# A change to a kernel

A Trainium2 kernel in Tile. Each change is traced through the code before it is run; then its result is given, and at the end why.

## The inputs

From the reference program:

~~~python
D_MODEL = 1024
BATCH = 1
SEQ = 1024
DEPTH = 1
DN_HEADS = 8
DN_DK = 128
DN_DV = 128
DN_CONV = 4
DN_CHUNK = 64
DIL_GROUPS = ((128, 1), (512, 4), (2048, 16))
DIL_HEADS = 4
DIL_DH = 128
ATT_BLOCK = 128
NORM_EPS = 1e-6
N_DIL = len(DIL_GROUPS)
DN_QK_W = DN_HEADS * DN_DK
DN_V_W = DN_HEADS * DN_DV
DIL_W = DIL_HEADS * DIL_DH
PROJ_SIZES = (DN_QK_W, DN_QK_W, DN_V_W, DN_V_W, DN_HEADS, DN_HEADS,
              N_DIL * DIL_W, N_DIL * DIL_W, N_DIL * DIL_W, DIL_W, D_MODEL, D_MODEL)
PROJ_W = sum(PROJ_SIZES)
kernel_name = "hybrid_deltanet_dilated_alibi_block"
_drawn_inputs = setup_inputs
def setup_inputs(seed: int = 0) -> dict:
    key = jax.random.key(seed)
    ks = jax.random.split(key, 12)
    f32 = jnp.float32
    x = jax.random.normal(ks[0], (BATCH, SEQ, D_MODEL), f32)
    norm_w = 1.0 + 0.01 * jax.random.normal(ks[1], (DEPTH, D_MODEL), f32)
    w_in = jax.random.normal(ks[2], (DEPTH, D_MODEL, PROJ_W), f32) * D_MODEL ** -0.5
    conv_w = jax.random.normal(ks[3], (DEPTH, DN_CONV, 2 * DN_QK_W + DN_V_W), f32) * DN_CONV ** -0.5
    a_log = jnp.log(jax.random.uniform(ks[4], (DEPTH, DN_HEADS), f32, 1.0, 16.0))
    dt = jnp.exp(jax.random.uniform(ks[5], (DEPTH, DN_HEADS), f32, np.log(1e-3), np.log(1e-1)))
    dt_bias = dt + jnp.log(-jnp.expm1(-dt))
    dn_norm_w = 1.0 + 0.01 * jax.random.normal(ks[6], (DEPTH, DN_DV), f32)
    w_o_dn = jax.random.normal(ks[7], (DEPTH, DN_V_W, D_MODEL), f32) * DN_V_W ** -0.5
    w_o_dil = jax.random.normal(ks[8], (DEPTH, DIL_W, D_MODEL), f32) * DIL_W ** -0.5
    w_out = jax.random.normal(ks[9], (DEPTH, D_MODEL, D_MODEL), f32) * D_MODEL ** -0.5
    final_norm_w = 1.0 + 0.01 * jax.random.normal(ks[10], (D_MODEL,), f32)
    return {"x": x, "norm_w": norm_w, "w_in": w_in, "conv_w": conv_w, "a_log": a_log,
            "dt_bias": dt_bias, "dn_norm_w": dn_norm_w, "w_o_dn": w_o_dn, "w_o_dil": w_o_dil,
            "w_out": w_out, "final_norm_w": final_norm_w}
def setup_inputs(seed=0):
    import zlib
    import numpy as np
    out = dict(_drawn_inputs(seed))
    spreads = {}
    factors = {'norm_w': 8.0, 'dn_norm_w': 8.0, 'final_norm_w': 5.84}
    for name, (base, spread) in spreads.items():
        noise = np.random.default_rng([zlib.crc32(name.encode()), seed]).standard_normal(out[name].shape)
        drawn = base * np.exp(spread * noise) if base else spread * noise
        out[name] = __import__('jax').numpy.asarray(drawn.astype(out[name].dtype))
    for name, factor in factors.items():
        out[name] = (out[name] * factor).astype(out[name].dtype)
    return out
~~~

## The kernel

This version passes the check below. Parts that the changes do not touch are left out, as marked.

~~~python
import math
from contextlib import ExitStack, contextmanager, nullcontext
import concourse.bass as bass
import concourse.tile as tile
from concourse import mybir
from concourse._compat import with_exitstack
from concourse.masks import make_identity
F32 = mybir.dt.float32
F32R = mybir.dt.float32r
AF = mybir.ActivationFunctionType
OP = mybir.AluOpType
PSUM = bass.MemoryType.PSUM
DRAM = bass.MemoryType.DRAM
S = 1024
D = 1024
EPS = 1e-6
NEG = 1e30
OFF = {"qa": 0, "ka": 1024, "va": 2048, "za": 3072, "ba": 4096, "qb": 4112, "kb": 5648,
       "vb": 7184, "zb": 8720, "ga": 9232, "gb": 10256}
PW = 11280
NH = 8
DIL = ((128, 1), (512, 4), (2048, 16))
AH = 4
AOPS = ("A11", "A12", "A22", "S1", "S2", "S3", "S4")
@with_exitstack
def hybrid_block(ctx: ExitStack, tc: tile.TileContext, x, norm_w, w_in, conv_w, a_log, dt_bias,
                 dn_norm_w, w_o_dn, w_o_dil, w_out, final_norm_w, out):
    nc = tc.nc
    V, A, G, T = nc.vector, nc.scalar, nc.gpsimd, nc.tensor
    consts = ctx.enter_context(tc.tile_pool(name="consts", bufs=1))
    aop_pool = ctx.enter_context(tc.tile_pool(name="aops", bufs=1))
    wp = ctx.enter_context(tc.tile_pool(name="wp", bufs=2))
    dp = ctx.enter_context(tc.tile_pool(name="dp", bufs=5))
    ps = ctx.enter_context(tc.tile_pool(name="ps", bufs=1, space=PSUM))
    dr = ctx.enter_context(tc.tile_pool(name="dr", bufs=1, space=DRAM))
    def pst(tag, bufs=1):
        return ps.tile([128, 512], F32, name="p_" + tag, tag=tag, bufs=bufs)
    def bc(ap, shape):
        return ap.to_broadcast(shape)
    pro = ExitStack()
    hp = pro.enter_context(tc.tile_pool(name="hp", bufs=1))
    def idv(p):
        return p
    def d4():
        return dp.tile([128, 1028], F32, name="d4", tag="d4")
    marks = {}
    @contextmanager
    def band(level):
        saved = tc.cur_priority
        tc.cur_priority = marks.get(level, level * 1000000)
        yield
        marks[level] = tc.cur_priority
        tc.cur_priority = saved
    @contextmanager
    def later(n):
        saved = tc.cur_priority
        tc.cur_priority = saved + n
        yield
        tc.cur_priority = saved
    rows = hp.tile([128, 128], F32, name="rows")
    nwr = hp.tile([1, S], F32, name="nwr")
    xts = []
    def load_x(t):
        xt = aop_pool.tile([128, S], F32, name=f"{('A22', 'S4')[t // 4]}{'HL'[t // 2 % 2]}{t % 2}")
        nc.sync.dma_start(xt, x[0, t * 128:(t + 1) * 128, :])
        xts.append(xt)
    with band(-4):
        V.memset(rows, 0.0)
        for t in range(4):
# ... lines 70 to 72 left out
    ident = consts.tile([128, 128], F32, name="ident")
    neghalf = consts.tile([128, 8], F32, name="neghalf")
    with band(-4):
        make_identity(nc, ident)
        G.memset(neghalf, -0.5)
    ORDER = (("a", "A11", "B11"), ("b", "S2", "T2"), ("a", "A12", "B21"), ("b", "S3", "T3"),
             ("c", "S1", "T1"), ("b", "A22", "T4"), ("c", "S4", "B22"))
    ORDER_LATE = (ORDER[0], ("o", "A12", "B21")) + (ORDER[1],) + ORDER[3:]
    ORDER_LEAD = (ORDER[0], ORDER[2]) + (ORDER[4], ORDER[1], ORDER[3]) + ORDER[5:]
    last_add = [None]
    def gemm_unit(*args, **kw):
        for _ in gemm_steps(*args, **kw):
            pass
    def gemm_steps(ops, raw, nk, dest, after, mid=None, late=False, third=None, ahead=0, lead=None):
        kh = nk // 2
        ko = range(kh)
        b11, b12, b21, b22 = raw(0, 0), raw(1, 0), raw(0, 1), raw(1, 1)
        src = {"B11": b11, "B12": b12, "B21": b21, "B22": b22}
        banks = {}
        seen = dict.fromkeys("abco", 0)
        d = {}
        def add(cb, half, bank):
            dst, vw = d[cb, half]
            last_add[0] = V.tensor_tensor(dst, vw(banks[bank]), dst, OP.add)
        def split(v, first=False):
            eng = G if first else V
            if first:
                wh, wl = (v.rearrange("p (k c) -> p k c", k=4) for v in lead["first"].pop(0))
            else:
                wh = wp.tile([128, 4, 128], F32R, name="wh", tag="wh", bufs=3)
                wl = wp.tile([128, 4, 128], F32R, name="wl", tag="wl", bufs=2)
            A.activation(wh[:, :kh], v, AF.Copy)
            i = eng.tensor_tensor(wl[:, :kh], v, wh[:, :kh].bitcast(F32), OP.subtract)
            if third and seen["b"] == 1:
                with tc.issue_after(i.ins):
                    third()
            return wh, wl
        eng = V if late else G
        t2 = lead["t2"] if lead else wp.tile([128, 4, 128], F32, name="t2", bufs=1)[:, :kh]
        early = [split(b11), split(b21)] if late else []
        def first_sums():
            e = lead["eng"] if lead else eng
            e.tensor_tensor(b12, b22, b12, OP.subtract)
            e.tensor_tensor(t2, b12, b11, OP.add)
            src["T3"], src["T2"] = b12, t2
        if not lead:
            first_sums()
        order = lead["order"] if lead else ORDER_LATE if late else ORDER
        def stationary(p):
            bn = order[p][2]
            if lead and p == 2:
                first_sums()
            if bn == ("T1" if lead else "T3"):
                (lead["eng"] if lead else G).tensor_tensor(b11, b22, t2, OP.subtract)
                G.tensor_tensor(b21, b21, t2, OP.subtract)
                src["T1"], src["T4"] = b11, b21
            return early.pop(0) if early else split(src[bn], lead and lead["first"])
        ready = [stationary(p) for p in range(2 if lead else ahead)]
        if lead:
# ... lines 132 to 134 left out
        for p, (bank, an, bn) in enumerate(order):
            if p + ahead < len(order) and not (lead and p < 2):
                ready.append(stationary(p + ahead))
            wh, wl = ready.pop(0)
            if seen[bank] == 0:
                banks[bank] = pst(lead["bank"][bank] if lead else "o" if bank == "o" else "g" + bank)
            pt = banks[bank]
            new = seen[bank] == 0
# ... lines 143 to 147 left out
            for n, (w, k, m) in enumerate(prods):
                T.matmul(pt, w[:, k], m, start=new and n == 0, stop=n == len(prods) - 1,
                         skip_group_check=not new)
                if ahead and n % 3 == 2 and not (lead and n == len(prods) - 1):
                    yield
            key = (bank, seen[bank])
# ... lines 154 to 156 left out
            elif key == ("b", 1):
                dst, vw = d[1, 0] = dest(1, 0)
                V.tensor_tensor(dst, vw(pt), vw(p1) if vp1 is idv else p1, OP.add)
                if mid:
                    mid()
            elif key == ("o", 1):
                dst, vw = d[0, 0] = dest(0, 0)
                V.tensor_tensor(dst, vw(pt), vw(p1) if vp1 is idv else p1, OP.add)
                after(0, 0)
            elif key == ("a", 2):
                dst, vw = d[0, 0] = dest(0, 0)
                A.activation(dst, vw(pt), AF.Copy)
                after(0, 0)
            elif key == ("b", 2):
                dst, vw = d[1, 1] = dest(1, 1)
                V.tensor_tensor(dst, vw(pt), vw(p1) if vp1 is idv else p1, OP.add)
            if key == (("b", 2) if lead else ("c", 1)):
                add(1, 1, "c")
                after(1, 1)
            elif key == ("b", 3):
                add(0, 1, "b")
                after(0, 1)
            elif key == ("c", 2):
                add(1, 0, "c")
                after(1, 0)
            if lead:
                yield
    weights = [None]
    def raw_tile():
        return wp.tile([128, 4, 128], F32, name="raw", tag="raw", bufs=6)
    def w_raw(w2d, c0, c1, nk, get=raw_tile, which=((0, 0), (1, 1), (1, 0), (0, 1)), tl=None):
        kh = nk // 2
        tl = {} if tl is None else tl
        for i, hf in which:
            tl[i, hf] = get()
            c = (c0, c1)[i]
            weights[0] = nc.sync.dma_start(tl[i, hf][:, :kh], w2d[hf * kh * 128:(hf + 1) * kh * 128, c:c + 128]
                                           .rearrange("(k p) c -> p k c", p=128))
        return lambda cb, hf: tl[cb, hf][:, :kh]
    w2 = w_in[0]
    def powneg(dst, src, n):
        G.tensor_tensor(dst, src, neghalf[:, :n], OP.pow)
    beta = consts.tile([128, NH, 8], F32, name="beta")
    gc = consts.tile([128, NH, 8], F32, name="gc")
    egc = consts.tile([128, NH, 8], F32, name="egc")
    egl = consts.tile([128, NH, 8], F32, name="egl")
    eglc = consts.tile([128, NH, 8], F32, name="eglc")
    gcr_d, egcr_d = (dr.tile([NH, S], F32, name=n) for n in ("gcr_d", "egcr_d"))
    dec_d, decq_d = ([dr.tile([128, 8, 128], F32, name=f"{n}{i}") for i in range(NH)] for n in ("dec", "decq"))
    order = ctx.enter_context(ExitStack())
    order.enter_context(tc.manual_schedule(engines={mybir.EngineType.PE}))
    lead_cols = [OFF["qb"], OFF["kb"]], [OFF["vb"], OFF["qb"] + 512]
    lead_tl = {}, {}
    def hp_raw():
        return hp.tile([128, 4, 128], F32, name="raw1", tag="raw1", bufs=4)
    def lead_raw(u, which):
        return w_raw(w2, *lead_cols[u], 8, (raw_tile, hp_raw)[u], which, lead_tl[u])
    alog_b = consts.tile([128, NH], F32, name="alog_b")
    dtb_b = consts.tile([128, NH], F32, name="dtb_b")
    wba = hp.tile([128, 8, 16], F32, name="wba")
    with band(-4):
        for p in ((0, 0), (0, 1)):
            for u in range(2):
# ... lines 220 to 230 left out
    ones = hp.tile([1, 128], F32, name="ones")
    V.memset(ones, 1.0)
    nwb = [pst("gb"), pst("gc")]
    for i, p in enumerate(nwb):
        T.matmul(p, ones, nwr[:, i * 512:(i + 1) * 512], start=True, stop=True)
    hops = {}
    s1, s2 = ([hp.tile([128, 512], F32, name=f"s{n}{t}") for t in range(4)] for n in "12")
    NAT = {"A11": lambda t: xts[t][:, :512], "A12": lambda t: xts[t][:, 512:], "S1": lambda t: s1[t],
# ... lines 239 to 241 left out
    def normed_rows(t):
        xt = xts[t]
        junk = aop_pool.tile([128, S], F32, name=f"S1{'HL'[t % 2]}0")
        st = hp.tile([128, 2], F32, name="xst", bufs=8)
        with band(-3):
            A.activation(junk, xt, AF.Square, accum_out=st[:, 0:1])
            G.tensor_scalar(st[:, 1:2], st[:, 0:1], 1.0 / D, EPS, OP.mult, OP.add)
            powneg(st[:, 0:1], st[:, 1:2], 1)
        rs[t] = st[:, 0:1]
    def scaled_rows(t, i):
        v = xts[t][:, i * 512:(i + 1) * 512]
        V.scalar_tensor_tensor(v, v, rs[t], nwb[i], OP.mult, OP.mult)
    banks4 = {}
    def turn(n, j, ts=range(4)):
        for t in ts:
            T.transpose(banks4[n, j][:, t * 128:(t + 1) * 128], NAT[n](t)[:, j * 128:(j + 1) * 128], ident)
    def turned_bank(n, j):
        banks4[n, j] = pst(("w", "ch")[j % 2], 2)
    def parts(n, j):
        if j % 2 == 0:
            hops.setdefault(n, [])
            banks4[n] = [aop_pool.tile([128, 2, 512], F32R, name=f"{n}{p}{j // 2}") for p in "HL"]
        h_t, l_t = (v[:, j % 2] for v in banks4[n])
        A.activation(h_t, banks4[n, j], AF.Copy)
        V.tensor_tensor(l_t, banks4[n, j], h_t.bitcast(F32), OP.subtract)
        hops[n].append((h_t, l_t))
    def part_of_rows(n, j):
        turned_bank(n, j)
        turn(n, j)
        parts(n, j)
    with band(-2):
        for t in range(4):
            normed_rows(t)
# ... lines 275 to 283 left out
    more = hp.tile([128, 2, 512], F32R, name="more")
    def lead_stream(units):
        def begin(u):
            b, r = units[u][0], lead_raws[u]
            return gemm_steps(hops, r, 8, lambda cb, hf: b[cb][1](hf), lambda cb, hf: b[cb][2](hf), ahead=1,
                              lead=lead[u])
        lead = [{"t2": hp.tile([128, 4, 128], F32, name="lt2", bufs=2), "order": o, "bank": dict(zip("abc", p)), "eng": e, "first": [
            [t[:, j] for j in range(2)] for t in (aop_pool.tile([128, 2, 512], F32R, name=f"S3{n}{i}") for i in range(2))]
            + ([[more[:, j] for j in range(2)]] if n == "L" else [])}
                for n, o, p, e in (("H", ORDER_LEAD, ("ga", "gb", "gc"), G), ("L", ORDER_LEAD, ("o", "o", "ga"), G))]
        COLS = ((), (0,), (1,), (2, 3))
        def product(u, n=None):
            for i in range(4):
                next(g[u])
                if n:
                    for j in COLS[i]:
                        part_of_rows(n, j)
                yield
        def second_half(t):
            with band(-1):
                normed_rows(t)
                scaled_rows(t, 0)
                scaled_rows(t, 1)
                V.tensor_tensor(s1[t - 4], NAT["S3"](t - 4), NAT["A22"](t - 4), OP.add)
        def sum_s2():
            with band(-3):
                for t in range(4):
                    (V if t > 1 else G).tensor_tensor(s2[t], s1[t], NAT["A11"](t), OP.subtract)
        def sum_s3():
            for t in range(4):
                V.tensor_tensor(NAT["S3"](t), NAT["A11"](t), NAT["S3"](t), OP.subtract)
        def sum_s4():
            for t in range(4):
                V.tensor_tensor(NAT["S4"](t), NAT["A12"](t), NAT["S2"](t), OP.subtract)
# ... lines 318 to 335 left out
        sum_s4()
        for n in ("A22", "S4", None):
            yield from product(1)
            yield from product(0, n)
        yield from product(1)
    ngc = consts.tile([128, NH, 8], F32, name="ngc")
    colp = consts.tile([128, 128], F32, name="colp")
    dnw = colp[:, 96:97]
    def cw(tap, blk):
        return colp[:, tap * 24 + blk:tap * 24 + blk + 1]
    def beta_decay():
        tri = hp.tile([128, 128], F32, name="tri")
        G.memset(tri, 1.0)
        G.affine_select(tri, tri, pattern=[[1, 128]], base=0, channel_multiplier=-1,
                        compare_op=OP.is_ge, fill=0.0)
        lastrow = hp.tile([128, 128], F32, name="lastrow")
        G.memset(lastrow, 1.0)
        G.affine_select(lastrow, lastrow, pattern=[[0, 128]], base=-127, channel_multiplier=1,
                        compare_op=OP.is_ge, fill=0.0)
        wst = hp.tile([128, 12, 32], F32R, name="wst")
        wdf = hp.tile([128, 12, 16], F32, name="wdf")
# ... lines 357 to 360 left out
        bas = dp.tile([128, 1028], F32, name="d4", tag="d4")[:32, :S]
        yield
        for hf, pairs in enumerate(((("A11", 0), ("A12", 4)), (("S1", 0), ("A22", 8)))):
            pba = pst("ch", 2)
            n = 0
            for an, w0 in pairs:
# ... lines 367 to 371 left out
            yield
        pbt = pst("w", 2)
        for t in range(8):
            T.transpose(pbt[:, t * 32:(t + 1) * 32], bas[:, t * 128:(t + 1) * 128], ident[:32, :32])
        pv3 = pbt[:, :256].rearrange("p (c s) -> p c s", s=32)
        ba = hp.tile([128, 8, 16], F32, name="ba")
# ... lines 378 to 380 left out
        g_t = {n: hp.tile([128, NH, 8], F32, name="g_" + n) for n in ("u", "e", "m", "l", "d", "r")}
        V.tensor_tensor(g_t["u"], ba[:, :, 8:16].rearrange("p c h -> p h c"),
                        bc(dtb_b[:, :, None], [128, NH, 8]), OP.add)
        V.tensor_scalar(g_t["m"], g_t["u"], 0.0, None, OP.max)
        V.tensor_scalar(g_t["d"], g_t["u"], -1.0, None, OP.mult)
        V.tensor_tensor(g_t["d"], g_t["d"], g_t["u"], OP.min)
        A.activation(g_t["e"], g_t["d"], AF.Exp)
        ea = hp.tile([128, NH], F32, name="ea")
        A.activation(ea, alog_b, AF.Exp)
        V.tensor_scalar(g_t["u"], g_t["e"], 1.0, None, OP.add)
        A.activation(g_t["l"], g_t["u"], AF.Ln)
        V.tensor_scalar(g_t["d"], g_t["u"], -1.0, None, OP.add)
        V.tensor_tensor(g_t["d"], g_t["e"], g_t["d"], OP.subtract)
        V.reciprocal(g_t["r"], g_t["u"])
# ... lines 395 to 406 left out
        gl = hp.tile([128, 64], F32, name="gl")
# ... lines 408 to 413 left out
        for src, dst in ((gcf, gcr_d), (egc.rearrange("p h c -> p (h c)"), egcr_d)):
# ... lines 415 to 417 left out
            gcr = hp.tile([64, 128], F32, name="gcr", bufs=2)
# ... lines 419 to 423 left out
    oB_d = [dr.tile([128, S], F32, name=f"oB{i}") for i in range(AH)]
    oA_d = [dr.tile([128, S], F32, name=f"oA{i}") for i in range(NH)]
    sg_d = {n: [dr.tile([128, S], F32, name=f"s{n}{i}") for i in range(8)] for n in ("a", "b")}
    def perm(g, ap):
        d = DIL[g][1]
        return ap if d == 1 else ap.rearrange("p (l r) -> p r l", r=d)
    def proj_unit(b0, b1):
        raw = w_raw(w2, b0[0], b1[0], 8)
        bb = (b0, b1)
        gemm_unit(hops, raw, 8, lambda cb, hf: bb[cb][1](hf), lambda cb, hf: bb[cb][2](hf))
    def att_dest(g, t):
        d = DIL[g][1]
        def dest(hf):
            if d == 1:
                return t[:, hf * 512:(hf + 1) * 512], idv
            n = 512 // d
            o = t[:, :S].rearrange("p (r l) -> p r l", r=d)[:, :, hf * n:(hf + 1) * n]
            return o, lambda p: perm(g, p)
        return dest
    def nop(hf):
        pass
    def silu_after(t):
        def f(hf):
            A.activation(t[:, hf * 512:(hf + 1) * 512], t[:, hf * 512:(hf + 1) * 512], AF.Silu)
        return f
    SC = 128.0 ** -0.5
    def attention(g, hh, t, st, nums):
        q, k, v = (t[n, g] for n in "qkv")
        num = ap_.tile([128, S], F32, name="num", bufs=3)
# ... lines 453 to 458 left out
        bias = ap_.tile([128, 256], F32, name="bias", bufs=2)
        G.tensor_scalar(bias[:, :kw], dist_b if banded else dist_2, coef, None, OP.mult)
        vt = ap_.tile([128, 8, 128], F32, name="vt", bufs=1)
        for hf in range(2):
# ... lines 463 to 467 left out
            yield
        blocks = [{} for _ in range(8)]
        def span(m):
            return 256 if banded and (m > 0 if g == 0 else m % 2 == 1) else 128
        def scores(m):
            n = span(m)
            pk = pst("ch", 2)
            T.matmul(pk[:, :n], q[:, m * 128:(m + 1) * 128], k[:, (m + 1) * 128 - n:(m + 1) * 128],
                     start=True, stop=True)
            sm = blocks[m]["sm"] = ap_.tile([128, 256], F32, name="sm")
            c_m, c_d = g * 16 + m, g * 16 + 8 + m
            V.tensor_tensor_reduce(sm[:, :n], pk[:, :n], bias[:, kw - n:kw], -SC, 1e38, OP.add, OP.min,
                                   st[:, c_m:c_m + 1])
            last_exp[0] = A.activation(sm[:, :n], sm[:, :n], AF.Exp, scale=-1.0, bias=st[:, c_m:c_m + 1],
                         accum_out=st[:, c_d:c_d + 1])
        def turned(m):
            n, sm = span(m), blocks[m]["sm"]
            pt = pst("w", 2)
            for i in range(n // 128):
                T.transpose(pt[:, i * 128:(i + 1) * 128], sm[:, i * 128:(i + 1) * 128], ident)
            pT = blocks[m]["pT"] = ap_.tile([128, 256], F32, name="pT")
            V.tensor_copy(pT[:, :n], pt[:, :n])
        def weighted(m):
            n, pT, j = span(m), blocks[m]["pT"], m % 4
            if j == 0:
                blocks[0]["po"] = pst("o")
            po = blocks[0]["po"]
            for i in range(n // 128):
                T.matmul(po[:, j * 128:(j + 1) * 128], vt[:, m + 1 - n // 128 + i],
                         pT[:, i * 128:(i + 1) * 128], start=i == 0, stop=i == n // 128 - 1)
            if j == 3:
                V.tensor_copy(num[:, (m - 3) * 128:(m + 1) * 128], po)
# ... lines 500 to 504 left out
    def merge(hh, st, nums, t):
        zs = t["z", 0]
        pt = pst("w", 2)
        T.transpose(pt[:48, :128], st, ident)
        sr = ap_.tile([48, 128], F32, name="sr", bufs=1)
        V.tensor_copy(sr, pt[:48, :128])
        s_d = dr.tile([3, 2, S], F32, name="s_d", tag="s_d", bufs=2)
        nc.sync.dma_start(s_d.rearrange("g k (m t) -> (g k m) t", t=128), sr)
        cm = ap_.tile([64, 2, 3, 16], F32, name="cm", bufs=1)
# ... lines 514 to 518 left out
        nm = ap_.tile([64, 16], F32, name="nm", bufs=1)
        yield
        def nat(v, g):
            return v.rearrange("p (r s) -> p s r", s=4) if g == 1 else v.rearrange("p (s r) -> p s r", r=4)
# ... lines 523 to 533 left out
        w_d = dr.tile([3, S], F32, name="w_d", tag="w_d", bufs=2)
# ... lines 535 to 539 left out
        for g in range(3):
            wb = ap_.tile([128, S], F32, name="wb", bufs=2)
# ... lines 542 to 551 left out
        nc.sync.dma_start(oB_d[hh], zs[:, :S])
    last_exp = [None]
    def decays(h):
        def row(c):
            r = ap_.tile([128, 2, 128], F32, name="dr", bufs=2)
            nc.sync.dma_start(r.rearrange("p c t -> p (c t)"),
                              gcr_d[h:h + 1, c * 128:(c + 2) * 128].to_broadcast([128, 256]))
            return r
        nxt = row(0)
        for c in range(0, 8, 2):
            yield
            r, e = nxt, ap_.tile([128, 2, 128], F32, name="de", bufs=2)
            if c < 6:
                nxt = row(c + 2)
            with tc.issue_after(last_exp[0].ins):
                for i in range(2):
                    A.activation(e[:, i], r[:, i], AF.Abs, bias=ngc[:, h, c + i:c + i + 1])
# ... lines 569 to 573 left out
    zsp_d = [dr.tile([128, S], F32, name=f"zsp{i}") for i in range(NH)]
    def dn_unit(h, pair, t):
        def dest(n):
            o = 0 if n == "z" else 3
            def f(hf):
                if n not in t:
                    t[n] = d4()
                    if n != "z":
                        V.memset(t[n][:, 0:3], 0.0)
                return t[n][:, o + hf * 512:o + (hf + 1) * 512], idv
            return f
        def z_after(hf):
            v = t["z"][:, hf * 512:(hf + 1) * 512]
            A.activation(v, v, AF.Silu)
            nc.sync.dma_start(zsp_d[h][:, hf * 512:(hf + 1) * 512], v)
# ... lines 589 to 593 left out
            def dest(hf, s=s):
                if not s:
                    s.append(d4())
                return s[0][:, hf * 512:(hf + 1) * 512], idv
            def af(hf, s=s, n=n, j=i + e):
                v = s[0][:, hf * 512:(hf + 1) * 512]
                A.activation(v, v, AF.Sigmoid)
                nc.sync.dma_start(sg_d[n][j][:, hf * 512:(hf + 1) * 512], v)
# ... lines 602 to 606 left out
    def merged_at(i, hf):
        return merged[i // 4][:, hf * 4:hf * 4 + 4, i % 4]
    def tok4(v):
        return v.rearrange("p (b t) -> p b t", t=128)
    def ya_pair(i):
        def block(e):
            t = ya[i]
            def dest(hf):
                if e not in t:
                    t[e] = d4()[:, :S]
                return t[e][:, hs[hf]], idv
            def gated(hf):
                V.tensor_tensor(merged_at(i + e, hf), tok4(t[e][:, hs[hf]]), tok4(t["sg", e][:, hs[hf]]), OP.mult)
            return (i + e) * 128, dest, gated
        return [block(e) for e in range(2)]
    def att_unit(hh, t, pair):
        def spec(n, g):
            def dest(hf):
                if (n, g) not in t:
                    t[n, g] = d4() if n in "qk" or n + str(g) == "v0" and hh == 0 else ap_.tile([128, S], F32, name="av", bufs=3)
                return att_dest(g, t[n, g])(hf)
            def after(hf):
                if n == "z":
                    silu_after(t[n, g])(hf)
            return OFF[n + "b"] + g * 512 + hh * 128, dest, after
        return [spec(*p) for p in pair]
    def att_head(hh, t):
        st = ap_.tile([128, 48], F32, name="st", bufs=2)
        nums = []
        return [attention(g, hh, t, st, nums) for g in range(3)] + [merge(hh, st, nums, t)]
    def unit_stream(units):
        def begin(u):
            b, w2d, ops = u
            raw = w_raw(w2d, b[0][0], b[1][0], 8)
            return gemm_steps(ops, raw, 8, lambda cb, hf: b[cb][1](hf), lambda cb, hf: b[cb][2](hf), ahead=1)
        def phase(i):
            return 0 if i < 5 * AH else 1 if i < len(units) - 4 else 2
# ... lines 644 to 651 left out
                        next(nxt)
                next(cur)
                yield
            for _ in cur:
                pass
    ATT00, ATT0, ATT1, ATT2 = (2.2, 3.13), (2.139, 3.1), (3.042, 4.541), (5.111, 5.892)
    MERGE, DECAY = (6.07, 6.52, 7.104, 7.12, 7.372, 7.42, 7.584, 7.672, 7.72), (2.417, 2.2)
    CONV, INVERSE = (0.34, 0.801), (0.454, 0.707)
    LEVELS, CHAIN = (0.046, 0.307), (0.307, 0.769)
    PREP, LOAD, OUT = (-0.138, -0.053, -0.001, 0.049, 0.07, 0.134, 0.168), 0.919, (0.897, 0.996, 1.233)
    FIRST, RAW, SUMS, GATES = 22, (8, 8, 8), (27, 27, 27), 5
    STAGES, STAGEO, GATED = (0.17, 0.573, 0.409), (0.249, 0.791), -0.257
    BETA = (0.226, 0.481, 1.321, 1.381, 1.945, 1.986, 2.141, 2.161)
    LOADS, SPLITS = (-0.447, -0.196, -0.06), (-0.728, -0.587, -0.448, -0.308, -0.145, -0.026, 0.182)
    events = []
    def spread(step, span, n):
        return [step + span[0] + (span[1] - span[0]) * i / n for i in range(n)]
    def add_stream(gen, positions):
        for p in positions:
            events.append((p, len(events), gen))
# ... lines 672 to 678 left out
    for h in range(NH):
        units += [dn_unit(h, "qk", heads[h]), dn_unit(h, "vz", heads[h])]
        if h == 0:
            units += [gate_pair(*g) for g in gates[:2]]
# ... lines 683 to 687 left out
    add_stream(unit_stream(units), spread(0, (0, len(units)), 28 * len(units)))
    def emit(until=None):
        for p, _, gen in sorted(events, key=lambda e: e[:2]):
            if until is None or p < until:
                next(gen, None)
        for e in list(events):
            if until is None or e[0] < until:
                events.remove(e)
    add_stream(beta_decay(), BETA)
    with band(-2):
        emit(2.25)
    pro.close()
    att = ExitStack()
    ap_ = att.enter_context(tc.tile_pool(name="att", bufs=2, reuse_waits="tile"))
    dist_b = ap_.tile([128, 256], F32, name="dist_b", bufs=1)
    G.iota(dist_b, pattern=[[-1, 256]], base=128, channel_multiplier=1,
           allow_small_or_imprecise_dtypes=True)
    G.affine_select(dist_b, dist_b, pattern=[[-1, 256]], base=128, channel_multiplier=1,
                    compare_op=OP.is_ge, fill=NEG)
    G.affine_select(dist_b, dist_b, pattern=[[1, 256]], base=0, channel_multiplier=-1,
                    compare_op=OP.is_ge, fill=NEG)
    dist_2 = ap_.tile([128, 128], F32, name="dist_2", bufs=1)
    G.iota(dist_2, pattern=[[-1, 128]], base=0, channel_multiplier=1,
           allow_small_or_imprecise_dtypes=True)
    G.affine_select(dist_2, dist_2, pattern=[[-1, 128]], base=0, channel_multiplier=1,
                    compare_op=OP.is_ge, fill=NEG)
# ... lines 714 to 724 left out
    dn = ExitStack()
    dnp = dn.enter_context(tc.tile_pool(name="dn", bufs=1, reuse_waits="tile"))
    wmask = dnp.tile([128, 64], F32, name="wm")
    G.memset(wmask, 1.0)
    wv = wmask.rearrange("p (a b) -> p a b", b=16)
    G.affine_select(wv, wv, pattern=[[-32, 4], [0, 16]], base=0, channel_multiplier=1,
                    compare_op=OP.is_ge, fill=0.0)
    G.affine_select(wv, wv, pattern=[[32, 4], [0, 16]], base=15, channel_multiplier=-1,
                    compare_op=OP.is_ge, fill=0.0)
    blk_d = [dr.tile([4, 16512], F32, name=f"blk{i}") for i in range(2)]
    inv_d = [[dr.tile([4, 16512], F32, name=f"inv{i}{j}") for j in range(2)] for i in range(2)]
    def diag(t):
        a = t[:, :]
        return bass.AP(tensor=a.tensor, offset=a.offset, ap=[[2064, 32], [128, 16], [1, 16]])
    def full(t):
        return t[:, :16384].rearrange("c (i j) -> i c j", j=128)
    def conv(dst, u, blk, hf):
        o = hf * 512
        vw = (lambda a: a.rearrange("p (c t) -> p c t", t=128)) if len(dst.shape) == 3 else idv
        A.activation(dst, vw(u[:, o:o + 512]), AF.Copy, scale=cw(0, blk))
        for tap in range(1, 4):
            V.scalar_tensor_tensor(dst, vw(u[:, o + tap:o + tap + 512]), cw(tap, blk), dst, OP.mult, OP.add)
            if tap == 3:
                A.activation(dst, dst, AF.Silu)
            yield
    def blocks(p):
        return p.rearrange("p (c t) -> p c t", c=4)
    def scaled(e, o, i, col):
        if e == "A":
            for c in range(4):
                A.activation(o[:, c], i[:, c], AF.Copy, scale=col[:, c:c + 1])
        else:
            V.tensor_tensor(o, i, bc(col[:, :, None], [128, 4, 128]), OP.mult)
    def dn_conv(h, hf, t, o):
        c0 = hf * 4
        qk = o["qk"] = dnp.tile([128, 4, 2, 128], F32, name="qk", bufs=3)
        yield from conv(qk[:, :, 0], t["k"], 8 + h, hf)
        yield from conv(qk[:, :, 1], t["q"], h, hf)
        vT = o["vT"] = dnp.tile([128, 512], F32, name="vT")
        yield from conv(vT, t["v"], 16 + h, hf)
    def dn_prep(h, hf, o):
        c0 = hf * 4
        qk, vT = o["qk"], o["vT"]
        R = dnp.tile([128, 4, 128], F32, name="R", tag="R", bufs=2)
        nc.sync.dma_start(R.rearrange("p c t -> p (c t)"),
                          egcr_d[h:h + 1, c0 * 128:(c0 + 4) * 128].to_broadcast([128, 512]))
        am = dnp.tile([128, 4, 128], F32, name="am", bufs=2)
        aq = dnp.tile([128, 4, 128], F32, name="aq", bufs=2)
        nc.sync.dma_start(am, dec_d[h][:, c0:c0 + 4])
        nc.sync.dma_start(aq, decq_d[h][:, c0:c0 + 4])
        qd = qk[:, :, 1]
        yield
        ssq = dnp.tile([128, 2, 4], F32, name="ssq", bufs=2)
        kd = dnp.tile([128, 4, 128], F32, name="kd", bufs=2)
        def square(s):
            pt = pst("w", 2)
            for c in range(4):
                T.transpose(pt[:, c * 128:(c + 1) * 128], qk[:, c, s], ident)
            for c in range(4):
                jk = dnp.tile([128, 128], F32, name="jk", bufs=1)
                A.activation(jk, pt[:, c * 128:(c + 1) * 128], AF.Square, accum_out=ssq[:, s, c:c + 1])
            return pt
        pt = square(0)
        scaled("A", kd, blocks(pt), eglc[:, h, c0:c0 + 4])
        sm = dnp.tile([128, 5, 4], F32, name="sm", bufs=2)
        rk, br, cc, ce, eq = (sm[:, i] for i in range(5))
        V.tensor_scalar(ssq[:, 0], ssq[:, 0], EPS, None, OP.add)
        powneg(rk, ssq[:, 0], 4)
        yield
        for i in range(2):
            pk = pst("w", 2)
            for j in range(2):
                c = 2 * i + j
                T.matmul(pk[:, j * 256:(j + 1) * 256], qk[:, c, 0], qk[:, c].rearrange("p s t -> p (s t)"),
                         start=True, stop=True)
            pv = pk.rearrange("p (c s t) -> p c s t", c=2, s=2)
            for s, m in ((0, am), (1, aq)):
                V.tensor_tensor(m[:, 2 * i:2 * i + 2], pv[:, :, s], m[:, 2 * i:2 * i + 2], OP.mult)
            yield
        V.tensor_tensor(br, rk, beta[:, h, c0:c0 + 4], OP.mult)
        V.tensor_tensor(cc, br, rk, OP.mult)
        V.scalar_tensor_tensor(ce, cc, -1.0, egc[:, h, c0:c0 + 4], OP.mult, OP.mult)
        scaled("A", am, am, cc)
        bd, vd = blk_d[hf], inv_d[hf]
        nc.sync.dma_start(full(bd), am)
        yield
        vp = dnp.tile([128, 4, 128], F32, name="vp", bufs=2)
        pt = pst("w", 2)
        for c in range(4):
            T.transpose(pt[:, c * 128:(c + 1) * 128], vT[:, c * 128:(c + 1) * 128], ident)
        scaled("A", vp, blocks(pt), br)
        yield
        square(1)
        V.tensor_scalar(eq, ssq[:, 1], EPS, 128.0 * EPS, OP.add, OP.mult)
        G.tensor_tensor(qd, qd, R, OP.mult)
        yield
        ab = dnp.tile([32, 16, 16], F32, name="ab")
        nc.sync.dma_start(ab, diag(bd))
        xb = dnp.tile([32, 2, 16, 16], F32, name="xb", bufs=2)
        tp = dnp.tile([32, 64], F32, name="tp")
        G.memset(xb[:, 0], 0.0)
        G.memset(xb[:, 0].rearrange("p i j -> p (i j)")[:, 0:256:17], 1.0)
        for j in range(15):
            ni, nn = 15 - j, j + 1
            tv = tp[:, :ni * nn].rearrange("p (i n) -> p i n", n=nn)
# ... lines 830 to 834 left out
        for s in (1, 0):
            nc.sync.dma_start(diag(vd[s]), xb[:, s])
        o.update(am=am, aq=aq, kd=kd, vp=vp, ce=ce, eq=eq)
    def dn_run(h, hf, o, state):
        c0 = hf * 4
        qk, am, aq, kd, vp, ce = (o[n] for n in ("qk", "am", "aq", "kd", "vp", "ce"))
        qd = qk[:, :, 1]
        X = dnp.tile([128, 4, 128], F32, name="X")
        XT = dnp.tile([128, 4, 128], F32, name="XT")
        for s, m in ((1, XT), (0, X)):
            nc.sync.dma_start(m, full(inv_d[hf][s]))
        yield
        def second(m, b):
            return m.rearrange("p c (a s b) -> p c a s b", s=2, b=b)[:, :, :, 1]
        def cols64(p, n=128):
            return p[:n, :256].rearrange("p (c m) -> p c m", c=4)
        def prod64(lhs, rhs):
            p = pst("ch", 2)
            for c in range(4):
                T.matmul(p[:, c * 64:(c + 1) * 64], lhs[:, c], rhs[:, c], start=True, stop=True)
            return p
        pw = prod64(am, second(XT, 16))
        V.tensor_tensor(Wv, cols64(pw), bc(wmask[:, None, :], [128, 4, 64]), OP.mult)
        yield
        pxt = prod64(X, Wv)
        xv = second(XT, 16)
        V.tensor_tensor(xv, xv, pxt[:, :256].rearrange("p (c a b) -> p c a b", c=4, b=16), OP.subtract)
        yield
        pt = pst("ch", 2)
        for c in range(4):
            T.transpose(pt[:, c * 128:(c + 1) * 128], XT[:, c], ident)
        pw = pst("ch", 2)
        for c in range(4):
            for i in range(2):
                r, q = slice(i * 64, i * 64 + 32), slice(i * 64 + 32, i * 64 + 64)
                T.matmul(pw[r, c * 32:(c + 1) * 32], am[q, c, r], XT[q, c, q], start=True, stop=True)
        A.activation(X, blocks(pt), AF.Copy)
        for r in (slice(0, 32), slice(64, 96)):
            A.activation(W32[r], pw[r, :128].rearrange("p (c m) -> p c m", c=4), AF.Copy)
        yield
        px = pst("ch", 2)
        for c in range(4):
            for i in range(2):
                r = slice(i * 64, i * 64 + 32)
                T.matmul(px[r, c * 32:(c + 1) * 32], X[r, c, r], W32[r, c], start=True, stop=True)
            T.matmul(px[32:64, c * 32:(c + 1) * 32], W32[:32, c], X[:32, c, :32], start=True, stop=True)
        for v, p, q in ((XT, 0, 32), (XT, 64, 96), (X, 32, 0)):
            A.activation(v[p:p + 32, :, q:q + 32], px[p:p + 32, :128].rearrange("p (c m) -> p c m", c=4), AF.Copy,
                         scale=-1.0)
        yield
        pw = pst("ch", 2)
        for c in range(4):
            T.matmul(pw[:64, c * 64:(c + 1) * 64], am[64:, c, :64], XT[64:, c, 64:], start=True, stop=True)
        W = Wv[:64]
        A.activation(W, pw[:64, :256].rearrange("p (c m) -> p c m", c=4), AF.Copy)
        yield
        pxt = pst("ch", 2)
        for c in range(4):
            T.matmul(pxt[:64, c * 64:(c + 1) * 64], X[:64, c, :64], W[:, c], start=True, stop=True)
        A.activation(XT[:64, :, 64:], pxt[:64, :256].rearrange("p (c m) -> p c m", c=4), AF.Copy, scale=-1.0)
        po = pst("o")
        for c in range(4):
            yield
            Sm = state[0]
            if Sm is None:
                rhs = vp[:, c]
            else:
                pk = pst("ch", 2)
                T.matmul(pk[:, :128], qk[:, c, 0], Sm, start=True, stop=True)
                rh = dnp.tile([128, 128], F32, name="rh")
                V.scalar_tensor_tensor(rh, pk[:, :128], ce[:, c:c + 1], vp[:, c], OP.mult, OP.add)
                rhs = rh
            yield
            py = pst("ch", 2)
            T.matmul(py[:, :128], XT[:, c], rhs, start=True, stop=True)
            y = dnp.tile([128, 128], F32, name="y")
            A.activation(y, py[:, :128], AF.Copy)
            yield
            oc = po[:, c * 128:(c + 1) * 128]
            if not (hf == 1 and c == 3):
                pS = pst("ch", 2)
                T.matmul(pS[:, :128], kd[:, c], y, start=True, stop=True)
                Sn = dnp.tile([128, 128], F32, name="Sn", bufs=2)
                if Sm is None:
                    V.tensor_copy(Sn, pS[:, :128])
                else:
                    V.scalar_tensor_tensor(Sn, Sm, egl[:, h, c0 + c:c0 + c + 1], pS[:, :128], OP.mult, OP.add)
                state[0] = Sn
            if Sm is not None:
                T.matmul(oc, qd[:, c], Sm, start=True, stop=False)
            T.matmul(oc, aq[:, c], y, start=Sm is None, stop=True)
        o["po"] = po
    def dn_out(h, hf, o):
        po, eq, vp = o["po"], o["eq"], o["vp"]
        so = dnp.tile([128, 2, 4], F32, name="so")
        for c in range(4):
            jk = dnp.tile([128, 128], F32, name="jk", bufs=1)
            A.activation(jk, po[:, c * 128:(c + 1) * 128], AF.Square, accum_out=so[:, 0, c:c + 1])
        V.scalar_tensor_tensor(so[:, 0], so[:, 0], 1.0 / 128, eq, OP.mult, OP.add)
        powneg(so[:, 1], so[:, 0], 4)
        on = vp
        yield
        scaled("V", on, blocks(po), so[:, 1])
        yield
        pt = pst("w", 2)
        for c in range(4):
            T.transpose(pt[:, c * 128:(c + 1) * 128], on[:, c], ident)
        zv = dnp.tile([128, 512], F32, name="zv", tag="R", bufs=2)
        nc.sync.dma_start(zv, zsp_d[h][:, hf * 512:(hf + 1) * 512])
        V.scalar_tensor_tensor(zv, pt, dnw, zv, OP.mult, OP.mult)
        nc.sync.dma_start(oA_d[h][:, hf * 512:(hf + 1) * 512], zv)
    Wv = dnp.tile([128, 4, 64], F32, name="Wv")
    W32 = dnp.tile([128, 4, 32], F32, name="W32")
    z512 = dnp.tile([128, 4, 128], F32, name="vp", bufs=2)
    G.memset(z512, 0.0)
    for pair in inv_d:
        for t in pair:
            nc.sync.dma_start(full(t), z512)
    def gate_unit(n, i):
        proj_unit(*gate_pair(n, i))
    def steps(positions):
        return [FIRST + 1 + p + min(max(p, 0), 1) for p in positions]
    state = None
    for n in range(2 * NH):
        h, hf = n // 2, n % 2
        state = state if hf else [None]
        o = {}
        add_stream(dn_conv(h, hf, heads[h], o), steps(spread(n - 1, CONV, 13)))
        add_stream(dn_prep(h, hf, o), steps([n + p for p in PREP] + spread(n, INVERSE, 16)))
        add_stream(dn_run(h, hf, o, state), steps([n + LOAD] + spread(n + 1, LEVELS, 7) + spread(n + 1, CHAIN, 12)))
        add_stream(dn_out(h, hf, o), steps([n + 1 + p for p in OUT]))
    END = steps([2 * NH + max(OUT)])[0]
    emit(END + 0.001)
    dn.close()
    fin = ctx.enter_context(tc.tile_pool(name="fin", bufs=1, reuse_waits="tile"))
    def merged_tiles():
        return [fin.tile([128, 8, 4, 128], F32, name=f"merged{i}") for i in range(2)]
    slots = [f"{n}{p}{t}" for n in ("A11", "S2", "A12", "S3", "S1", "A22", "S4") for p in "HL" for t in "01"]
    def stage(lo, hi, ops_d, kb):
        u, v = (fin.tile([128, S], F32, name="sg", bufs=4) for _ in range(2))
# ... lines 975 to 985 left out
    sa_d, so_d = ({n: dr.tile([4, 128, 512], F32, name=f"{m}{n}_d") for n in ("S1", "S2", "S3", "S4")}
                  for m in "ao")
    def load(t, srcs):
        w = S // len(srcs)
        for i, src in enumerate(srcs):
            v = t[:, i * w:(i + 1) * w]
            nc.sync.dma_start(v.rearrange("p (k c) -> p k c", k=src.shape[1]) if len(src.shape) == 3 else v, src)
    def split_block(t, tags, eng=V):
        h_t, l_t = (aop_pool.tile([128, S], F32R, name=tg) for tg in tags)
        A.activation(h_t, t, AF.Copy)
        eng.tensor_tensor(l_t, t, h_t.bitcast(F32), OP.subtract)
        return h_t, l_t
    SEQ = tuple(n for _, n, _ in ORDER)
    def sources(n, src, ops_d, t):
        if n[0] == "S":
            return [ops_d[n][2 * t:2 * t + 2].rearrange("k p c -> p k c")]
        return [src(4 * (n != "A11") + 2 * t + j, int(n == "A22")) for j in range(2)]
    def operand(n, ops, place, tile_of, srcs_of, eng=lambda t: V):
        r = []
        for t in range(2):
            tl = tile_of(n, t)
            if srcs_of:
                load(tl, srcs_of(n, t))
            h_t, l_t = split_block(tl, [f"{place[n]}{p}{t}" for p in "HL"], eng(t))
            r += [(h_t[:, j * 512:(j + 1) * 512], l_t[:, j * 512:(j + 1) * 512]) for j in range(2)]
        ops[n] = r
    def a_src(n, t):
        return sources(n, lambda k, hf: oA_d[k][:, hf * 512:(hf + 1) * 512], sa_d, t)
    def o_src(n, t):
        return sources(n, lambda k, hf: w_out[0, k * 128:(k + 1) * 128, hf * 512:(hf + 1) * 512], so_d, t)
    def d4_tile(n, t):
        return d4()[:, :S]
    wait = [v.rearrange("p a b c -> p (a b c)") for v in merged_tiles()]
    def wait_tile(n, t):
        j = SEQ.index(n)
        return wait[j // 2][:, (j % 2) * 2048 + t * S:(j % 2) * 2048 + (t + 1) * S]
    def stage_a(kb):
        a11, s2, a12, s3 = (wait_tile(n, kb // 2)[:, kb % 2 * 512:][:, :512] for n in SEQ[:4])
        u, s = (fin.tile([128, S], F32, name="sg", bufs=4) for _ in range(2))
# ... lines 1025 to 1049 left out
    def branch_loads(i):
        for e in range(2):
            ya[i]["sg", e] = fin.tile([128, S], F32, name="sg", bufs=4)
            nc.sync.dma_start(ya[i]["sg", e], sg_d["a"][i + e])
        yield
    def allocate_merged():
        merged.extend(merged_tiles())
        yield
    YB = len(units) - 4
# ... lines 1059 to 1073 left out
    def split_w(v, kh=4):
        wh = wp.tile([128, 4, 128], F32R, name="wh", tag="wh", bufs=3)
        wl = wp.tile([128, 4, 128], F32R, name="wl", tag="wl", bufs=2)
        A.activation(wh[:, :kh], v, AF.Copy)
        V.tensor_tensor(wl[:, :kh], v, wh[:, :kh].bitcast(F32), OP.subtract)
        return wh, wl
    def product(banks, w, mov):
        wh, wl = w
        for half, pt in enumerate(banks):
            for i, m in enumerate(mov):
                h_m, l_m = (v[:, half * 512:(half + 1) * 512] for v in m)
                T.matmul(pt, wh[:, i], h_m, start=i == 0, stop=False)
                T.matmul(pt, wh[:, i], l_m, start=False, stop=False)
                T.matmul(pt, wl[:, i], h_m, start=False, stop=i + 1 == len(mov))
    spins = [1]
    def two_banks():
        r = []
        for _ in range(2):
            r.append(pst(*(("ga", 1), ("gb", 1), ("gc", 1), ("o", 1))[spins[0] % 4]))
            spins[0] += 1
        return r
    OSEQ = tuple(n for _, n, _ in ORDER_LATE)
# ... lines 1096 to 1101 left out
    def b_loads(i):
        raw = raw_tile()
        nc.sync.dma_start(raw, w_o_dil[0][:, i * 128:(i + 1) * 128].rearrange("(k p) c -> p k c", p=128))
        sg = fin.tile([128, S], F32, name="sg", bufs=4)
        nc.sync.dma_start(sg, sg_d["b"][i])
        return raw, sg
# ... lines 1108 to 1117 left out
        for hf in range(2):
# ... lines 1119 to 1130 left out
    for i in (0, 2, 4, 6):
        mine = []
        xr, y = [], []
        for e in range(2):
            xr.append(fin.tile([128, S], F32, name="sg", bufs=4))
            nc.sync.dma_start(xr[e], x[0, (i + e) * 128:(i + e + 1) * 128, :])
            y.append(d4()[:, :D])
        st = fin.tile([128, 2, 4], F32, name="fst", bufs=2)
        done = [0, 0]
        last = i == 6
        def residual(xr=xr, y=y):
            G.tensor_tensor(y[1][:, hs[0]], y[1][:, hs[0]], xr[1][:, hs[0]], OP.add)
        def normed(cb, hf, xr=xr, y=y, st=st, done=done, i=i, last=last, mine=mine):
# ... lines 1144 to 1159 left out
            def store(part=(0, 1), y=y[cb], c=s[:, 3:4], o=out[0, (i + cb) * 128:(i + cb + 1) * 128, :], last=last, cb=cb):
                for e in part:
                    q, f = hs[e], fnw[e]
                    if last and cb and e:
                        A.activation(y[:, q], y[:, q], AF.Copy, scale=c)
                    else:
                        V.scalar_tensor_tensor(y[:, q], y[:, q], c, f, OP.mult, OP.mult)
                    if last:
                        nc.sync.dma_start(o[:, q], y[:, q])
                if not last:
                    nc.sync.dma_start(o, y)
# ... lines 1171 to 1177 left out
        def stores(p=pending):
            while p:
                p.pop(0)()
# ... lines 1181 to 1184 left out
_INS = ["x", "norm_w", "w_in", "conv_w", "a_log", "dt_bias", "dn_norm_w", "w_o_dn", "w_o_dil", "w_out",
        "final_norm_w"]
_OUTS = [((1, 1024, 1024), "float32")]
def kernel(**inputs):
# ... lines 1189 to 1195 left out
    for name in _INS:
        a = _np.ascontiguousarray(inputs[name])
        arrays[f"in_{name}_dram"] = a
        args.append(nc.dram_tensor(f"in_{name}_dram", a.shape, _mybir.dt.from_np(a.dtype), kind="ExternalInput").ap())
    for i, (shape, dtype) in enumerate(_OUTS):
        dt = _mybir.dt.from_np(_np.dtype(dtype))
        args.append(nc.dram_tensor(f"out_{i}_dram", shape, dt, kind="ExternalOutput").ap())
# ... lines 1203 to 1208 left out
~~~

## The check

Each version is built for the chip and then run in the instruction-level simulator with its race detector on. The run must end, and the outputs must be finite and agree with the reference within bounds. A version can fail by a data race, a semaphore race, a deadlock, NaN or inf, wrong values, a read of memory that it has not written, or a refusal by the build. The simulator fills memory that was never written with NaN and refuses most reads of bytes that still belong to an earlier tile. Tile gives a tile its slot at its first write; tiles of one tag take their slots in the order in which the code first writes them, while other ready work may be reordered; a deadlock over slots is found when the kernel is built.

## Change 1, to the kernel above

~~~diff
--- before.py
+++ after.py
@@ -116,7 +116,8 @@
             e.tensor_tensor(t2, b12, b11, OP.add)
             src["T3"], src["T2"] = b12, t2
         if not lead:
-            first_sums()
+            with tc.issue_after(last_pow[0].ins) if last_pow[0] and eng is G else nullcontext():
+                first_sums()
         order = lead["order"] if lead else ORDER_LATE if late else ORDER
         def stationary(p):
             bn = order[p][2]
@@ -182,6 +183,7 @@
             if lead:
                 yield
     weights = [None]
+    last_pow = [None]
     def raw_tile():
         return wp.tile([128, 4, 128], F32, name="raw", tag="raw", bufs=6)
     def w_raw(w2d, c0, c1, nk, get=raw_tile, which=((0, 0), (1, 1), (1, 0), (0, 1)), tl=None):
@@ -195,7 +197,7 @@
         return lambda cb, hf: tl[cb, hf][:, :kh]
     w2 = w_in[0]
     def powneg(dst, src, n):
-        G.tensor_tensor(dst, src, neghalf[:, :n], OP.pow)
+        return G.tensor_tensor(dst, src, neghalf[:, :n], OP.pow)
     beta = consts.tile([128, NH, 8], F32, name="beta")
     gc = consts.tile([128, NH, 8], F32, name="gc")
     egc = consts.tile([128, NH, 8], F32, name="egc")
@@ -774,22 +776,21 @@
         nc.sync.dma_start(aq, decq_d[h][:, c0:c0 + 4])
         qd = qk[:, :, 1]
         yield
-        ssq = dnp.tile([128, 2, 4], F32, name="ssq", bufs=2)
+        ssq = dnp.tile([128, 4], F32, name="ssq", bufs=2)
         kd = dnp.tile([128, 4, 128], F32, name="kd", bufs=2)
-        def square(s):
-            pt = pst("w", 2)
-            for c in range(4):
-                T.transpose(pt[:, c * 128:(c + 1) * 128], qk[:, c, s], ident)
-            for c in range(4):
-                jk = dnp.tile([128, 128], F32, name="jk", bufs=1)
-                A.activation(jk, pt[:, c * 128:(c + 1) * 128], AF.Square, accum_out=ssq[:, s, c:c + 1])
-            return pt
-        pt = square(0)
+        pt = pst("w", 2)
+        for c in range(4):
+            T.transpose(pt[:, c * 128:(c + 1) * 128], qk[:, c, 0], ident)
+        for c in range(4):
+            jk = dnp.tile([128, 128], F32, name="jk", bufs=1)
+            A.activation(jk, pt[:, c * 128:(c + 1) * 128], AF.Square, accum_out=ssq[:, c:c + 1])
         scaled("A", kd, blocks(pt), eglc[:, h, c0:c0 + 4])
+        vp = dnp.tile([128, 4, 128], F32, name="vp", bufs=2)
+        A.activation(vp, qd, AF.Square)
         sm = dnp.tile([128, 5, 4], F32, name="sm", bufs=2)
         rk, br, cc, ce, eq = (sm[:, i] for i in range(5))
-        V.tensor_scalar(ssq[:, 0], ssq[:, 0], EPS, None, OP.add)
-        powneg(rk, ssq[:, 0], 4)
+        V.tensor_scalar(ssq, ssq, EPS, None, OP.add)
+        powneg(rk, ssq, 4)
         yield
         for i in range(2):
             pk = pst("w", 2)
@@ -807,15 +808,16 @@
         scaled("A", am, am, cc)
         bd, vd = blk_d[hf], inv_d[hf]
         nc.sync.dma_start(full(bd), am)
-        yield
-        vp = dnp.tile([128, 4, 128], F32, name="vp", bufs=2)
+        pt = pst("w", 2)
+        for c in range(4):
+            T.matmul(pt[:, c:c + 1], vp[:, c], ones, start=True, stop=True)
+        V.tensor_scalar(eq, pt[:, :4], EPS, 128.0 * EPS, OP.add, OP.mult)
+        yield
         pt = pst("w", 2)
         for c in range(4):
             T.transpose(pt[:, c * 128:(c + 1) * 128], vT[:, c * 128:(c + 1) * 128], ident)
         scaled("A", vp, blocks(pt), br)
         yield
-        square(1)
-        V.tensor_scalar(eq, ssq[:, 1], EPS, 128.0 * EPS, OP.add, OP.mult)
         G.tensor_tensor(qd, qd, R, OP.mult)
         yield
         ab = dnp.tile([32, 16, 16], F32, name="ab")
@@ -843,6 +845,9 @@
         XT = dnp.tile([128, 4, 128], F32, name="XT")
         for s, m in ((1, XT), (0, X)):
             nc.sync.dma_start(m, full(inv_d[hf][s]))
+        for c in range(4):
+            nc.sync.dma_start(Wv[:, c].rearrange("p (a b) -> p a b", b=16),
+                              full(inv_d[hf][1])[:, c].rearrange("i (a s b) -> i a s b", s=2, b=16)[:, :, 1])
         yield
         def second(m, b):
             return m.rearrange("p c (a s b) -> p c a s b", s=2, b=b)[:, :, :, 1]
@@ -853,7 +858,7 @@
             for c in range(4):
                 T.matmul(p[:, c * 64:(c + 1) * 64], lhs[:, c], rhs[:, c], start=True, stop=True)
             return p
-        pw = prod64(am, second(XT, 16))
+        pw = prod64(am, Wv)
         V.tensor_tensor(Wv, cols64(pw), bc(wmask[:, None, :], [128, 4, 64]), OP.mult)
         yield
         pxt = prod64(X, Wv)
@@ -931,7 +936,7 @@
             jk = dnp.tile([128, 128], F32, name="jk", bufs=1)
             A.activation(jk, po[:, c * 128:(c + 1) * 128], AF.Square, accum_out=so[:, 0, c:c + 1])
         V.scalar_tensor_tensor(so[:, 0], so[:, 0], 1.0 / 128, eq, OP.mult, OP.add)
-        powneg(so[:, 1], so[:, 0], 4)
+        last_pow[0] = powneg(so[:, 1], so[:, 0], 4)
         on = vp
         yield
         scaled("V", on, blocks(po), so[:, 1])
@@ -943,6 +948,8 @@
         nc.sync.dma_start(zv, zsp_d[h][:, hf * 512:(hf + 1) * 512])
         V.scalar_tensor_tensor(zv, pt, dnw, zv, OP.mult, OP.mult)
         nc.sync.dma_start(oA_d[h][:, hf * 512:(hf + 1) * 512], zv)
+    ones = dnp.tile([128, 1], F32, name="ones")
+    G.memset(ones, 1.0)
     Wv = dnp.tile([128, 4, 64], F32, name="Wv")
     W32 = dnp.tile([128, 4, 32], F32, name="W32")
     z512 = dnp.tile([128, 4, 128], F32, name="vp", bufs=2)
~~~

### Trace

1. Hunks in the diff's order.
 - `gemm_steps`: `first_sums()` now runs under `tc.issue_after(last_pow[0].ins)` if a pow is recorded and `eng is G`.
 - `last_pow = [None]` is new, and `powneg` returns its instruction.
 - `dn_prep`, second segment: `ssq` shrinks to [128, 4], `square(0)` is inlined, and `vp` (tag vp, 2 slots) is created here and first written by `A.activation(vp, qd, AF.Square)`.
 - `dn_prep`, fifth segment: four one-column matmuls of `vp[:, c]` with `ones` into a "w" bank, then `eq` from that bank. `square(1)` goes.
 - `dn_run`: four DMAs fill `Wv` from `inv_d[hf][1]`, and `prod64(am, Wv)` replaces the strided operand.
 - `dn_out`: records its pow in `last_pow`.
 - `ones` is rebound to a [128, 1] tile in `dnp`.

2. `issue_after`. `nullcontext` is in the imports. `last_pow` is bound before any generator body reaches it. The first `dn_out` sets it. The pow needs `so`, thus `po`, whose matmuls were emitted earlier. The sums are emitted after that pow on the same engine, so the edge runs from earlier to later and alone makes no cycle. With `late`, `eng` is V and no edge is added. Closed by `if last_pow[0] and eng is G`.

3. `ones`. The old [1, 128] tile is used by `T.matmul(p, ones, nwr[...])`, which is traced before the rebinding. `dn_prep` reads the name when its generator runs, in `emit(END + 0.001)`, after `G.memset(ones, 1.0)`. The shape [128, 1] matches the 128 channels of the contraction. Closed.

4. Arithmetic of `eq`. `vp[:, c]` is [channel, token] of q squared. As stationary operand against ones it gives one sum per token in `pt[:, c:c+1]`, so `pt[:, :4]` has the shape of `eq`. Each matmul has `start=True`. The Trainium skill, on PSUM, says that this clears written-bits over the bank and leaves data, so earlier columns survive. V reads one PSUM input, which is legal. The Square reads `qd` before `G.tensor_tensor(qd, qd, R, OP.mult)` changes it, two segments later in program order, so Tile tracks that hazard. The value is the same sum of squares as before. Closed.

5. `Wv` by DMA. Source rows: `full(...)[:, c]` is [128, 128], split as a=4, s=2, b=16 with s=1 kept, giving [128, 4, 16]. The destination is [128, 4, 16]. That equals `second(XT, 16)` for column block c. The preceding tenant of `Wv` is `W = Wv[:64]` in the sixth run segment of unit n-1, around n + 0.27, and the new load is at n + 0.919, so readers precede it in trace order. `inv_d` was zeroed by `z512` and its diagonal blocks written before the run. No open point remains.

6. The moved first write of `vp`. Question: is a slot free when PE needs its data? The segments of `dn_prep` fall at PREP: loads n-0.138, Square of `vp` n-0.053, two product segments n-0.001 and n+0.049, then the `ones` matmuls in the segment at n+0.07, and the transposes of `vT` at n+0.134.
 `dn_out(m)` has three segments at m+1.897, m+1.996 and m+2.233. It holds `on = vp`. The second writes `on`, and the third reads it: `T.transpose(pt[:, ...], on[:, c], ident)`.
 For every position from 1 upward `steps` adds the same constant, 24.

7. Run by hand. Tag vp has 2 slots.
 - `z512` takes the first and frees it after the zeroing DMAs.
 - n=0: `vp0`. n=1: `vp1`, in the slot `z512` left. Both slots are then live.
 - n=2: Square of `vp2` is emitted at 25.947 and needs `vp0` or `vp1` released. `vp1` is still wanted by `dn_run(1)`, whose chain begins near 26.307. `vp0` is written again by `dn_out(0)` at 25.996 and last read by its transposes at 26.233.
 - The matmuls `T.matmul(pt[:, c:c + 1], vp[:, c], ones, ...)` for n=2 are emitted at 26.07, before 26.233.
 So on PE the order is: matmuls on `vp2` (26.07), then transposes of `vp0` (26.233).

8. May PE change that order? `order.enter_context(tc.manual_schedule(engines={mybir.EngineType.PE}))` places PE on a manual schedule, entered before the lead products. The printed lines show no `order.close()`, and the fine position lists suggest that PE keeps emission order. So the matmuls on `vp2` wait for the Square; the Square waits for the slot of `vp0`; that slot waits for transposes queued behind the same matmuls on PE. That is a closed cycle. The same overlap recurs for the later n.

9. Was the cycle present before? The old first write of `vp` was `scaled("A", vp, blocks(pt), br)` at n+0.134, also ahead of n+0.233. It waited on A only, holding one "w" bank. `square(1)` and the transposes of `dn_out` could use the other "w" bank in turn, since a freed slot may be taken again. The first PE reader of `vp` was `rhs = vp[:, c]` or the sum in the chain of `dn_run`, after n+1.3. Thus PE never waited on `vp(n)` before releasing `vp(n-2)`. The new PE read at n+0.07 is what closes the loop.

10. Other places. Shrinking `ssq` leaves `rk` from `powneg(rk, ssq, 4)` with matching [128, 4] shapes. The extra "w" bank use ends at V's read of `pt[:, :4]`. Space growth is the slot of the 4-byte-wide `ones`, so space is no issue. The left-out lines of `dn_prep` lie in the inverse loop or right behind it and do not bear on the cycle.

11. Weighing. Values, shapes and the new DMAs hold up. The slot cycle of steps 6 to 8 exists on every schedule with PE in program order, beginning at n=2, and would be met at build time. The remaining doubt is whether a left-out line ends the manual PE order earlier. The forecast is a deadlock over the `vp` slots.

Verdict before the run: it deadlocks (chance of passing: 9 in 100).

### Result

The version deadlocked.

~~~text
DeadlockException: Deadlock detected!
Tile vp_6401 (needed by I-6402, InstActivation from kernel.py::789) is waiting for a slot of tag 'vp' (without tag= or offset=, a tile's tag is its name) of pool 'dn' (bufs=2); all of that tag's slots are held by vp_5599, vp_6010.
Tile R_6751 (needed by I-6752, InstDMACopy from kernel.py::771) is waiting for a slot of tag 'R' (without tag= or offset=, a tile's tag is its name) of pool 'dn' (bufs=2); all of that tag's slots are held by R_6351, zv_6551.
Tile am_6753 (needed by I-6755, InstDMACopy from kernel.py::775) is waiting for a slot of tag 'am' (without tag= or offset=, a tile's tag is its name) of pool 'dn' (bufs=2); all of that tag's slots are held by am_5963, am_6353.
Tile vT_6671 (needed by I-6672, InstActivation from kernel.py::746) is waiting for a slot of tag 'vT' (without tag= or offset=, a tile's tag is its name) of pool 'dn' (bufs=1); all of that tag's slots are held by vT_6265.
Tile wh_6575 (needed by I-6577, InstActivation from kernel.py::104) is waiting for a slot of tag 'wh' (without tag= or offset=, a tile's tag is its name) of pool 'wp' (bufs=3); all of that tag's slots are held by wh_6409, wh_6425, wh_6502.
Tile raw_6566 (needed by I-6567, InstDMACopy from kernel.py::195) is waiting for a slot of tag 'raw' (without tag= or offset=, a tile's tag is its name) of pool 'wp' (bufs=6); all of that tag's slots are held by raw_6158, raw_6160, raw_6162, raw_6164, raw_6562, raw_6564.
Tile aq_6754 (needed by I-6756, InstDMACopy from kernel.py::776) is waiting for a slot of tag 'aq' (without tag= or offset=, a tile's tag is its name) of pool 'dn' (bufs=2); all of that tag's slots are held by aq_5964, aq_6354.
Tile wl_6503 (needed by I-6505, InstTensorTensor from kernel.py::105) is waiting for a slot of tag 'wl' (without tag= or offset=, a tile's tag is its name) of pool 'wp' (bufs=2); all of that tag's slots are held by wl_6410, wl_6426.
[cut]
~~~

## Trying a fix

Steps 7 and 8 found it. The message's first line, vp_6401 needed by I-6402 at line 789, is the early Square; vp_5599 and vp_6010 hold both slots. The message is cut. The squares need storage outside tag vp, whose first write must return to `scaled("A", vp, blocks(pt), br)`.

~~~diff
--- before.py
+++ after.py
@@ -786,6 +786,4 @@
             A.activation(jk, pt[:, c * 128:(c + 1) * 128], AF.Square, accum_out=ssq[:, c:c + 1])
         scaled("A", kd, blocks(pt), eglc[:, h, c0:c0 + 4])
-        vp = dnp.tile([128, 4, 128], F32, name="vp", bufs=2)
-        A.activation(vp, qd, AF.Square)
         sm = dnp.tile([128, 5, 4], F32, name="sm", bufs=2)
         rk, br, cc, ce, eq = (sm[:, i] for i in range(5))
@@ -811,5 +809,7 @@
         pt = pst("w", 2)
         for c in range(4):
-            T.matmul(pt[:, c:c + 1], vp[:, c], ones, start=True, stop=True)
+            jk = dnp.tile([128, 128], F32, name="jk", bufs=1)
+            A.activation(jk, qd[:, c], AF.Square)
+            T.matmul(pt[:, c:c + 1], jk, ones, start=True, stop=True)
         V.tensor_scalar(eq, pt[:, :4], EPS, 128.0 * EPS, OP.add, OP.mult)
         yield
@@ -817,4 +817,5 @@
         for c in range(4):
             T.transpose(pt[:, c * 128:(c + 1) * 128], vT[:, c * 128:(c + 1) * 128], ident)
+        vp = dnp.tile([128, 4, 128], F32, name="vp", bufs=2)
         scaled("A", vp, blocks(pt), br)
         yield
~~~

Each square now waits only for the preceding `jk`, whose readers and writers stand earlier in emission order, so the TensorE matmul no longer waits on a later transpose. `qd` is still unscaled there. Tag `jk` keeps one slot of the same size, so the patch adds no space. The remaining risk is a second fault hidden by the deadlock: the added order on GpSimd, the `Wv` loads, or left-out lines. A pass is the likelier outcome. Chance of passing: 77 in 100.

The patched version passed the check.

The run confirms that the deadlock is gone; it tests no other hunk alone, and the patched version was not run on a chip. The patch cures the fault and keeps the other parts of the change. "Each square now waits only for the preceding `jk`" is false: each also waits for `qd` from `conv`. "Need" and "must" in the paragraph before the patch are too strong: by the emission order a third slot of tag `vp` would also break the cycle, space apart, but no run tried it. Given up is one early Square: four now alternate with the matmuls over one `jk` slot. The cause leans on step 8's guess about left-out lines.

## Why change 1 failed

A tile takes its slot at its first write, so no instruction of an engine in fixed order may depend on that write if a later instruction of the same engine must run before the slot is released. The first half comes from the section on the check, the PE order from `tc.manual_schedule`. Before the change, the first write of `vp` stood at `scaled("A", vp, blocks(pt), br)`, and no PE instruction read the tile until the chain of `dn_run`, behind the releasing transposes.

On a chip. The build stops while the instructions are being ordered, so no program exists and nothing reaches a chip.

The trace in hindsight. Steps 6 to 8 decided it.

Step 4 is false: `qd` changes "two segments later". The Square is in the segment at n-0.053 and `G.tensor_tensor(qd, qd, R, OP.mult)` at n+0.168, five segments later. Step 5 is false: `Wv` last used "around n + 0.27". Its last read is at n + 0.046 + 0.261*5/7, or n+0.232. Step 7 is loose with "near 26.307": the `CHAIN` list starts there, but `dn_run(1)` first reads `vp1` one segment sooner, in the last of the `LEVELS` segments, at 24 + 2 + 0.046 + 0.261*6/7, or 26.270. Step 9 is false in counting the sum as a PE reader of `vp`: the sum is a Vector instruction, emitted at n+1.270 at the earliest. The matmul that reads `rhs` comes first at n+1.307, behind the transposes at n+0.233. None of these changes the verdict.

Step 8 rested on a guess, that no left-out line ends the PE order before these instructions; the results fit it. The message does not print the unit number. The patched version keeps the new `issue_after` edge and the `Wv` DMAs and passes with them, though no run tested either alone.

To carry over. When a tile's first write moves earlier, or the tile gains a reader on an engine with a fixed order, check whether freeing the slot that the write takes needs, directly or through other engines, an instruction that comes later on the reader's engine.
